# A change to a kernel

A Trainium2 kernel in raw Bass. Each change is traced through the code before it is run; then its result is given, and at the end why.

## The inputs

From the reference program:

~~~python
D_MODEL = 1024
BATCH = 1
SEQ = 256
DEPTH = 1
A_HEADS = 8
A_KV_HEADS = 2
A_HEAD_DIM = 64
IDX_HEADS = 8
IDX_DIM = 64
TOPK_MAX = 256
B_HEADS = 8
B_HEAD_DIM = 64
A_WIDTH = A_HEADS * A_HEAD_DIM
B_WIDTH = B_HEADS * B_HEAD_DIM
MIX_WIDTH = A_WIDTH + B_WIDTH
A_KV_WIDTH = A_KV_HEADS * A_HEAD_DIM
IDX_Q_WIDTH = IDX_HEADS * IDX_DIM
IN_SPLITS = (A_WIDTH, A_KV_WIDTH, A_KV_WIDTH, IDX_Q_WIDTH, IDX_DIM, IDX_HEADS,
             B_WIDTH, B_WIDTH, B_WIDTH, B_HEADS)
IN_COLS = sum(IN_SPLITS)
Q_BLOCK = 128
N_GROUPS = 4
EXPERTS_PER_GROUP = 8
N_EXPERTS = N_GROUPS * EXPERTS_PER_GROUP
TOPK_EXPERT = 2
D_FF_EXPERT = D_MODEL // 4
N_MOD = 6
EPS = 1e-6
HG_HEADS = 4
HG_KDIM = 128
HG_VDIM = 128
HG_WIDTH = HG_HEADS * HG_KDIM
CHUNK = 32
LRU_WIDTH = 512
LRU_BLOCKS = 8
LRU_BLOCK_DIM = LRU_WIDTH // LRU_BLOCKS
CONV_WIDTH = 4
LRU_C = 8.0
D_MIX = HG_WIDTH + LRU_WIDTH
D_IN = 4 * HG_WIDTH + 2 * LRU_WIDTH
D_FF = -(-8 * D_MODEL // (3 * 256)) * 256
def setup_inputs(seed=0):
    out = dict(first_inputs(seed))
    for name, value in second_inputs(seed + 1).items():
        if name != "x":
            out[name + "_2"] = value
    return out
def setup_inputs(seed=0):
    import zlib
    import numpy as np
    out = dict(_drawn_inputs(seed))
    spreads = {}
    factors = {'g_mix': 2.753,
     'g_out_a': 8.0,
     'g_out_b': 8.0,
     'g_ffn': 7.174,
     'b_group': 8.0,
     'b_router': 8.0,
     'g_final': 15.637,
     'mix_norm_w_2': 3.579,
     'hg_norm_w_2': 24.143,
     'lru_ba_2': 55.975,
     'lru_bx_2': 40.81,
     'ffn_norm_w_2': 13.013,
     'final_norm_w_2': 7.468,
     'conv_b_2': 5.985}
    for name, (base, spread) in spreads.items():
        noise = np.random.default_rng([zlib.crc32(name.encode()), seed]).standard_normal(out[name].shape)
        drawn = base * np.exp(spread * noise) if base else spread * noise
        out[name] = __import__('jax').numpy.asarray(drawn.astype(out[name].dtype))
    for name, factor in factors.items():
        out[name] = (out[name] * factor).astype(out[name].dtype)
    return out
~~~

## The kernel

This version passes the check below. Parts that the changes do not touch are left out, as marked.

~~~python
from contextlib import ExitStack
import concourse.bass as bass
from concourse import mybir
F32 = mybir.dt.float32
I32 = mybir.dt.int32
U32 = mybir.dt.uint32
ALU = mybir.AluOpType
ACT = mybir.ActivationFunctionType
AX = mybir.AxisListType
ENG = mybir.EngineType
P = 128
L = 256
BLK = L // P
D = 1024
KT = D // P
EPS = 1e-6
HEADS = 8
# ... lines 18 to 22 left out
GROUPS, PER_GROUP = 4, 8
EXPERTS = GROUPS * PER_GROUP
FE = 256
PAIRS = 2 * L
WIN = 64
WINDOWS = L // WIN
COLS = PAIRS + WIN
# ... lines 30 to 38 left out
BIG = 3.0e38
SLOTS = 4
# ... lines 41 to 52 left out
LATE = ([("expert", e, 3) for e in range(EXPERTS)]
        + [("in2", 0, 1), ("in2", 1, 2), ("in2", 2, 1), ("in2", 3, 2)]
        + [("out2", c, 1) for c in range(2)] + [("ffn", c, 2) for c in range(FFN_N)]
# ... lines 56 to 63 stand in the diff
         + [(kind, c, dmas, n % SLOTS) for n, (kind, c, dmas) in enumerate(LATE)])
SLOT, ARRIVED = {}, {}
_counts = [0] * SLOTS
for _kind, _c, _dmas, _slot in ORDER:
    _counts[_slot] += 16 * _dmas
    SLOT[_kind, _c], ARRIVED[_kind, _c] = _slot, _counts[_slot]
assert EXPERTS % SLOTS == 0
PA_ROWS = {}
PB_ROWS = {}
# ... lines 73 to 81 left out
N_CONST, N_PAR_A, N_PAR, N_WR = 10, 5, 16, 5
# ... lines 83 to 89 left out
def build(nc, x, c, w_ada, b_ada, g_mix, w_in, b_forget, g_out_a, g_out_b, w_out, g_ffn, w_group,
# ... lines 91 to 93 left out
    with ExitStack() as ctx:
        def sb(name, shape, dt=F32):
            return ctx.enter_context(nc.sbuf_tensor(name, shape, dt))
        def sem(name):
            return ctx.enter_context(nc.semaphore(name))
        ring = sb("ring", [P, SLOTS, SLOT_F])
        xT = sb("xT", [P, KT, L])
        hT = sb("hT", [P, KT, L])
        sq = sb("sq", [P, KT, L])
        mixT = sb("mixT", [P, KT, L])
        tok = sb("tok", [P, BLK, D])
        ident = sb("ident", [P, P])
        ones = sb("ones", [P, P])
# ... lines 107 to 109 left out
        mod = sb("mod", [P, 48])
        gains = sb("gains", [P, 2, KT])
        silu_c = sb("silu_c", [P, KT])
        rstd = sb("rstd", [P, 2, L])
        small = sb("small", [P, 64])
        arena = sb("arena", [P, 15760])
        wins_i = sb("wins_i", [1, WINDOWS, EXPERTS + SLOTS], I32)
        flag_i = sb("flag_i", [1, 1], I32)
        idx_u = sb("idx_u", [P, 2, BLK, 8], U32)
        def cut(at, *shape):
            n = 1
            for s in shape:
                n *= s
            v = arena[:, at:at + n]
            if len(shape) == 2:
                v = v.rearrange("p (a b) -> p a b", b=shape[1])
            if len(shape) == 3:
                v = v.rearrange("p (a b c) -> p a b c", b=shape[1], c=shape[2])
            return v
# ... lines 129 to 151 left out
        head_row = cut(11648, HEADS, P)
# ... lines 153 to 161 left out
        xsT = cut(0, KT, COLS)
        xw = cut(4608, 2 * KT, 2 * WIN).rearrange("p (u k) n -> p u k n", u=2)
        y_sb = cut(6656, D)
        act_g = cut(7680, FE)
        act_e = cut(7936, FE)
        put = cut(8192, 2 * BLK, 2, WIN).rearrange("p (u b) h r -> p u b h r", u=2)
        turned = cut(10240, 2, 512)
        rank = cut(11264, BLK, EXPERTS + 2)
        w_all = cut(11332, BLK, EXPERTS + 2)
        pick = cut(9216, BLK, PAIRS)
        col_no = cut(13600, PAIRS)
# ... lines 173 to 180 stand in the diff
        k_ = cut(2048, HG, L)
# ... lines 182 to 200 left out
        tokf = tok[:].rearrange("p b d -> p (b d)")
# ... lines 202 to 215 left out
        def state(ch):
            return tokf[:, (ch - 1) * 512:ch * 512] if ch <= 4 else sqf[:, (ch - 5) * 512:(ch - 4) * 512]
        def piece(at, *shape):
            n = 1
            for v in shape:
                n *= v
# ... lines 222 to 230 stand in the diff
        counts = piece(304, EXPERTS)
# ... lines 232 to 241 stand in the diff
        w_top = piece(494, 2, BLK)
        wins_f = piece(498, EXPERTS)
        most = piece(530, 1)
        lb = small[:, 0:4]
        one_lb = small[:, 4:8]
# ... lines 247 to 255 left out
        tok_std = small[:, 38:40]
        ps = ctx.enter_context(nc.psum_tensor("ps", [P, 8, 512], F32))
        arrived = [sem(f"arrived{i}") for i in range(SLOTS)]
        chunk_used = sem("chunk_used")
# ... lines 260 to 266 left out
        x_there, par_a_there, par_there, wr_there, lru_there = sem("x_there"), sem("par_a_there"), sem("par_there"), sem("wr_there"), sem("lru_there")
        consts_ready = sem("consts_ready")
        pool_step, dve_step, act_step = sem("pool_step"), sem("dve_step"), sem("act_step")
# ... lines 270 to 280 stand in the diff
        forget_abs, forget_ln, log_f_ready = sem("forget_abs"), sem("forget_ln"), sem("log_f_ready")
        cum_done, cum_taken = sem("cum_done"), sem("cum_taken")
        logits_done, logits_taken, logits_ready = sem("logits_done"), sem("logits_taken"), sem("logits_ready")
        probs_ready, diag_ready = sem("probs_ready"), sem("diag_ready")
# ... lines 285 to 291 stand in the diff
        gather_done, gather_taken_a, gather_taken_v = sem("gather_done"), sem("gather_taken_a"), sem("gather_taken_v")
        ki_moved, k_moved = sem("ki_moved"), sem("k_moved")
        pad_ready = sem("pad_ready")
        windows_copied, rows_found = sem("windows_copied"), sem("rows_found")
        gate_up_used = sem("gate_up_used")
        gu_done, silu_done, act_ready = sem("gu_done"), sem("silu_done"), sem("act_ready")
        turn_done, turn_taken, y_taken_a, y_taken_v = sem("turn_done"), sem("turn_taken"), sem("y_taken_a"), sem("y_taken_v")
# ... lines 299 to 451 left out
        def _(pool):
# ... lines 453 to 481 left out
                      allow_small_or_imprecise_dtypes=True).then_inc(consts_ready, 1)
# ... lines 483 to 498 stand in the diff
                for odd in range(2):
# ... lines 500 to 503 left out
        def _(pe):
            def chunk_there(kind, c):
                pe.wait_ge(arrived[SLOT[kind, c]], ARRIVED[kind, c])
            def sum_squares(i, bank, col=0, tiles=range(KT), n=L):
                for k in tiles:
                    last = pe.matmul(ps[:, bank, col:col + n], lhsT=ones[:], rhs=sq[:, k, :],
                                     start=k == tiles[0], stop=k == tiles[-1])
                last.then_inc(ssq_ready, 1)
# ... lines 512 to 573 left out
            def ada_cols(c):
                n, at = ada_width(c) // 2 // P, ada_columns(c)[0]
# ... lines 576 to 581 stand in the diff
            def bank_of_unit():
# ... lines 583 to 767 left out
            def out_a(m):
                w = weights("out", m // 4, KT, 512)
                for k in range(4):
                    last = pe.matmul(ps[:, 4 + m // 2, (m % 2) * L:(m % 2 + 1) * L],
                                     lhsT=w[:, k, (m % 4) * P:(m % 4 + 1) * P], rhs=mixT[:, k, :],
                                     start=m % 2 == 0 and k == 0, stop=k == 3, skip_group_check=True)
                last.then_inc(mo_done, 1)
# ... lines 775 to 790 left out
            def out_part(kind, ch, half, tiles, last_of=None):
                w = weights(kind, ch, KT, 512)
                for m in tiles:
# ... lines 794 to 798 left out
                    if last_of is not None:
                        last.then_inc(mo_done, 1)
                        if m == tiles[-1]:
                            pe.wait_ge(mo_done, last_of)
                            pe.sem_inc(chunk_used, 1)
            pe.wait_ge(std_ready, STD["b"])
            for k in range(4):
                pe.wait_ge(pv_taken, 2 * k + 10)
# ... lines 807 to 853 stand in the diff
                        gu_w, _ = expert_weights(e0 + h)
                        last = pe.matmul(ps[WIN * h:WIN * (h + 1), 0, :].rearrange("p (g n) -> p g n", g=2),
                                         lhsT=xw[:, u, k, WIN * h:WIN * (h + 1)], rhs=gu_w[:, :, k, :],
                                         start=k == 0, stop=k == KT - 1)
                return last
            def turn(u):
                for b in range(BLK):
                    pe.transpose(ps[:, 1, FE + b * P:FE + (b + 1) * P], put[:, u, b].rearrange("p h r -> p (h r)"),
                                 ident[:])
                for f in range(2):
                    last = pe.transpose(ps[:, 1, f * P:(f + 1) * P], act_e[:, f * P:(f + 1) * P], ident[:])
                return last
            def down(e0, u):
                for half in range(2):
                    for k in range(2):
                        for h in range(2):
                            _, dn = expert_weights(e0 + h)
                            at = k * P + WIN * h
                            last = pe.matmul(ps[WIN * h:WIN * (h + 1), 2 + half, :], lhsT=turned[:, u, at:at + WIN],
                                             rhs=dn[:, k, half * 512:(half + 1) * 512], start=k == 0, stop=k == 1)
                return last
            def combine(u, tiles):
                for j in tiles:
# ... lines 877 to 911 stand in the diff
                        with pe.Fori(0, WINDOWS) as w:
                            n = i * (2 * WINDOWS) + w + u * WINDOWS
                            for h in range(2):
                                pe.wait_ge(arrived[e0 + h], i * 48 + ARRIVED["expert", e0 + h])
                            pe.wait_ge(windows_copied, n + 1)
                            gate_up(e0, 0).then_inc(gu_done, 1)
                            pe.wait_ge(act_ready, n + 2)
                            turn(0).then_inc(turn_done, 1)
                            pe.wait_ge(turn_taken, n + 1)
# ... lines 921 to 1106 left out
        def _(act):
# ... lines 1108 to 1119 left out
            def squares(i, src, ready, first, second):
                for half, n in ((0, first), (1, second)):
                    act.wait_ge(ready, n)
                    act.activation(sq[:, 4 * half:4 * half + 4, :], src[:, 4 * half:4 * half + 4, :], ACT.Square
                                   ).then_inc(sq_ready[i], 1)
            def std_of(i, n, bank=6, parts=1):
                act.wait_ge(ssq_ready, SSQ[i])
                act.activation(rstd[:].rearrange("p a t -> p (a t)")[:, 0:parts * L], ps[:, bank, 0:parts * L],
                               ACT.Sqrt, scale=1.0 / n, bias=EPS).then_inc(std_ready, 1)
            def add_shift(i, shift):
                for k in range(KT):
                    act.wait_ge(scaled[i], k + 1)
                    act.activation(hT[:, k, :], hT[:, k, :], ACT.Identity, bias=mod[:, shift + k:shift + k + 1]
                                   ).then_inc(h_ready[i], 1)
# ... lines 1134 to 1150 left out
            for k in (0, 1, 4, 5):
                act.activation(hT[:, k, :], ps[:, 4 + k // 2, (k % 2) * L:(k % 2 + 1) * L], ACT.Identity, bias=mod[:, k:k + 1],
                               scale=gains[:, 0, k:k + 1]).then_inc(h0_a, 1)
# ... lines 1154 to 1169 left out
            def take_row(c):
                act.wait_ge(ada_rows_done, c + 2)
                act.activation(row[:, 0:ada_width(c) // 2], ps[:, 7, 0:ada_width(c) // 2], ACT.Copy).then_inc(row_taken, 1)
# ... lines 1173 to 1177 left out
            load_par_b(("conv_w", conv_w_2[0].rearrange("w n -> (w n)")), ("conv_b", conv_b_2[0]), ("lru_ba", lru_ba_2[0]))
# ... lines 1179 to 1185 stand in the diff
            take(qI[:, 1, :], whole)
# ... lines 1187 to 1189 left out
            def take_values(b, half):
                u = unit.n
                if half:
                    act.wait_ge(tile_ready, u + 1)
                    act.activation(forget[:, 0, 8 * b:8 * b + 8], ps[:, u % 2, 252:260], ACT.Copy).then_inc(bf_taken, 1)
# ... lines 1195 to 1206 left out
            def softmax(p):
                for half in range(2):
# ... lines 1209 to 1212 left out
                    act.activation(prob[:, half, 0:P], logit[:, half, 0:P], ACT.Exp,
                                   bias=neg_max[:, n, 0:1], accum_out=p_sum[:, n, 0:1]).then_inc(act_step, 1)
# ... lines 1215 to 1263 left out
            mixed(6)
# ... lines 1265 to 1293 stand in the diff
                act.wait_ge(gu_done, n + 1)
                if y_sem is chunk_used:
                    act.sem_inc(gate_up_used, 1)
                act.wait_ge(act_ready, n + 1)
                act.activation(act_g, ps[:, 0, 0:FE], ACT.Silu).then_inc(silu_done, 1)
                act.wait_ge(turn_done, n + 1)
                act.activation(turned[:, u, :], ps[:, 1, :], ACT.Copy).then_inc(turn_taken, 1)
# ... lines 1301 to 1414 left out
        def _(ve):
            step = Count()
            def own(k=1):
                ve.wait_ge(dve_step, step.up(k))
            def rstd_of(i, parts=1):
                ve.wait_ge(std_ready, STD[i])
                r = rstd[:].rearrange("p a t -> p (a t)")[:, 0:parts * L]
                ve.reciprocal(r, r).then_inc(dve_step, 1)
                own()
            def scale(i, dst, gain):
                for k in range(KT):
                    ve.scalar_tensor_tensor(dst[:, k, :], xT[:, k, :], gain[:, k:k + 1], rstd[:, 0, :],
                                            ALU.mult, ALU.mult).then_inc(scaled[i], 1)
# ... lines 1428 to 1460 left out
            def ada_steps(c):
                w, part = weights("ada", c, KT, ada_width(c)), ada_part(c)
                ve.wait_ge(arrived[SLOT["ada", c]], ARRIVED["ada", c])
# ... lines 1464 to 1469 left out
                                            ).then_inc(ada_part_ready if k == DVE_K - 1 else dve_step, 1)
# ... lines 1471 to 1476 stand in the diff
            ve.wait_ge(par_tr, 2)
# ... lines 1478 to 1602 left out
            ve.wait_ge(std_ready, STD["a"])
            ve.reciprocal(rstd[:, 0, :], rstd[:, 0, :]).then_inc(dve_step, 1)
            own()
            for i in range(4):
                ve.wait_ge(mo_done, 2 * i + 2)
                ve.tensor_tensor(out_tmp[:, i % 2], ps[:, 4 + i, :].rearrange("p (k t) -> p k t", k=2),
                                 rstd[:, 0, :].unsqueeze(1).broadcast_to([P, 2, L]), ALU.mult).then_inc(dve_step, 1)
                own()
# ... lines 1611 to 1675 stand in the diff
            ve.tensor_tensor(prod, R_one, place.rearrange("p b e -> p (b e)").unsqueeze(1).broadcast_to(
                [P, 2, BLK * EXPERTS]), ALU.mult).then_inc(dve_step, 1)
            own()
            ve.tensor_reduce(cols.rearrange("p c b -> p (c b)"), prod.rearrange("p c (b e) -> p (c b) e", b=BLK),
                             AX.X, ALU.add).then_inc(dve_step, 1)
            own()
# ... lines 1682 to 1687 stand in the diff
                                        ).then_inc(pick_ready, 1)
            for w in range(WINDOWS):
# ... lines 1690 to 1697 stand in the diff
            own()
            ve.reciprocal(w_top[:, 0, :], w_top[:, 0, :]).then_inc(dve_step, 1)
            own()
            ve.tensor_tensor(w_top[:, 1, :], w_top[:, 0, :], e_diff, ALU.mult).then_inc(dve_step, 1)
# ... lines 1702 to 1705 left out
            for ch in range(2):
                for b in range(BLK):
                    ve.scalar_tensor_tensor(w_all[:, b, 0:EXPERTS], R_one[:, ch, b * EXPERTS:(b + 1) * EXPERTS],
# ... lines 1709 to 1728 stand in the diff
            def result():
                ve.tensor_copy(y_sb[:, 512:1024], ps[:, 3, :]).then_inc(y_taken_v, 1)
            def load(lo, n):
# ... lines 1732 to 1744 stand in the diff
                        gated(i * 2 + u)
                        windows(i * 2 + (u + 1), 1 - u, starts[2 * u:2 * u + 2], i * SLOTS + (2 * u + 2), None)
                        ve.wait_ge(chunk_used, i * SLOTS + (2 * u + 2))
                        result()
            with ve.Else():
# ... lines 1750 to 1756 stand in the diff
            for j in range(KT):
                ve.wait_ge(comb_done, j // 2 + 1)
                ve.scalar_tensor_tensor(xT[:, j, :], ps[:, 4 + j // 2, (j % 2) * L:(j % 2 + 1) * L], mod[:, 40 + j:41 + j], xT[:, j, :], ALU.mult,
                                        ALU.add).then_inc(comb_taken, 1)
            for k in range(KT):
                if k % 4 == 0:
                    ve.wait_ge(sq_ready[2], k // 4 + 1)
# ... lines 1764 to 1945 left out
~~~

## The check

Each version is built for the chip and then run in the instruction-level simulator with its race detector on. The run must end, and the outputs must be finite and agree with the reference within bounds. A version can fail by a data race, a semaphore race, a deadlock, NaN or inf, wrong values, a read of memory that it has not written, or a refusal by the build. The simulator fills memory that was never written with NaN and refuses most reads of bytes that still belong to an earlier tile.

## Change 1, to the kernel above

~~~diff
--- before.py
+++ after.py
@@ -56,8 +56,10 @@
         + [("down", c, 1) for c in range(DOWN_N)])
 NUMBER = {(kind, c): n for n, (kind, c, _) in enumerate(LATE)}
 ADA0_OWN = (3, 4, 6)
-STD = {"tok": 1, "b": 2, "a": 3, 1: 4, 3: 5, 2: 6, 4: 7, 6: 8}
-SSQ = {"b": 1, "a": 2, 1: 3, 3: 4, 2: 5, 4: 6, 6: 7}
+STD = {"tok": 1, "b": 2, "a": 3, 3: 4, 2: 5, 4: 6, 6: 7}
+SSQ = {"b": 1, "a": 2, 3: 3, 2: 4, 4: 5, 6: 6}
+GROUP_COLS = 8
+ROUTE_COLS = GROUP_COLS + EXPERTS
 ORDER = ([("ada0", 0, 3, 0), ("ada0", 5, 1, 1), ("ada0", 7, 1, 2), ("in", 0, 1, 3), ("ada", 0, 1, 0), ("in", 1, 1, 1), ("in", 2, 2, 2), ("ada", 1, 1, 0), ("in", 3, 2, 3),
           ("ada", 2, 1, 1), ("ada", 3, 1, 0), ("in", 4, 1, 2), ("ada", 4, 1, 1), ("ada", 5, 1, 0),
           ("out", 0, 1, 1), ("out", 1, 1, 3)]
@@ -173,8 +175,8 @@
         strict = cut(14112, P)
         tmp_cols = cut(14240, PAIRS)
         route = cut(14752, 624)
-        wr = sb("wr", [P, KT, GROUPS + EXPERTS])
-        brow = sb("brow", [1, 8 + GROUPS + EXPERTS])
+        wr = sb("wr", [P, KT, ROUTE_COLS])
+        brow = sb("brow", [1, 8 + ROUTE_COLS])
         n1k = HG * L
         raw_q = cut(0, HG, L)
         f_ = cut(1024, HG, L)
@@ -222,9 +224,10 @@
             v = route[:, at:at + n]
             return v.rearrange("p (a b) -> p a b", b=shape[1]) if len(shape) == 2 else (
                 v.rearrange("p (a b c) -> p a b c", b=shape[1], c=shape[2]) if len(shape) == 3 else v)
-        g8 = piece(0, BLK, 8)
         g_top = piece(16, BLK, 8)
-        e_log = piece(32, BLK, EXPERTS)
+        lg_all = piece(532, BLK, ROUTE_COLS)
+        g8 = lg_all[:, :, 0:GROUP_COLS]
+        e_log = lg_all[:, :, GROUP_COLS:ROUTE_COLS]
         e_top = piece(96, BLK, 8)
         R_one = piece(112, 2, BLK * EXPERTS)
         R_chosen = piece(240, BLK, EXPERTS)
@@ -232,10 +235,16 @@
         upto = piece(336, EXPERTS)
         starts_f = piece(368, EXPERTS)
         place = piece(400, BLK, EXPERTS)
-        g_one = piece(464, BLK, GROUPS)
+        g_exp = piece(464, BLK, GROUPS)
         g_pen = piece(472, BLK, GROUPS)
         cols = piece(480, 2, BLK)
         e_idx = piece(484, BLK, 2)
+        c_tok = cut(12960, ROUTE_COLS)
+        p16 = cut(12928, 16)
+        shift_q = small[:, 52:60]
+        shift_rows = tokf[0:KT, 1920:2048]
+        shift_part = tokf[:, 1920:2048]
+        raw_rows = rstd[:, 1, :]
         g_idx = piece(488, BLK)
         g_sum = piece(490, BLK)
         e_diff = piece(492, BLK)
@@ -270,11 +279,11 @@
         par_tr, par_taken = sem("par_tr"), sem("par_taken")
         xT_tr, xT_ready = sem("xT_tr"), sem("xT_ready")
         silu_c_ready, ada_done, mod_ready = sem("silu_c_ready"), sem("ada_done"), sem("mod_ready")
-        sq_ready = {i: sem(f"sq_ready{i}") for i in (1, 2, 3, 4, 6)}
+        sq_ready = {i: sem(f"sq_ready{i}") for i in (2, 4, 6)}
         ssq_ready = sem("ssq_ready")
         std_ready = sem("std_ready")
-        scaled = {i: sem(f"scaled{i}") for i in range(1, 6)}
-        h_ready = {1: sem("h_ready1")}
+        scaled = {i: sem(f"scaled{i}") for i in range(2, 6)}
+        z_ready, raw_taken, raw_turned, tok_scale = sem("z_ready"), sem("raw_taken"), sem("raw_turned"), sem("tok_scale")
         tile_ready, tile_taken = sem("tile_ready"), sem("tile_taken")
         dots_ready, dots_taken = sem("dots_ready"), sem("dots_taken")
         score_raw, sel_ready = sem("score_raw"), sem("sel_ready")
@@ -285,7 +294,7 @@
         pt_done, pt_taken, pv_done, pv_taken = sem("pt_done"), sem("pt_taken"), sem("pv_done"), sem("pv_taken")
         mix_ready = sem("mix_ready")
         mo_done, mo_taken = sem("mo_done"), sem("mo_taken")
-        route_done, gate_max, gate_exp = sem("route_done"), sem("gate_max"), sem("gate_exp")
+        route_done, gate_max = sem("route_done"), sem("gate_max")
         top_diff, top_exp = sem("top_diff"), sem("top_exp")
         htr_done, htr_taken_a = sem("htr_done"), sem("htr_taken_a")
         choice_ready, rank_done, pick_ready, windows_ready = sem("choice_ready"), sem("rank_done"), sem("pick_ready"), sem("windows_ready")
@@ -483,16 +492,17 @@
             pool.iota(col_no[:], [[1, PAIRS]], base=0, channel_multiplier=0,
                       allow_small_or_imprecise_dtypes=True).then_inc(consts_ready, 1)
             pool.wait_ge(tile_ready, 1)
+            pool.memset(wr[:, :, GROUPS:GROUP_COLS], 0.0).then_inc(pad_ready, 1)
             pool.dma_start(wr[:, :, 0:GROUPS], w_group[0].rearrange("(k p) g -> p k g", p=P)).then_inc(wr_there, 16)
             for g in range(GROUPS):
-                pool.dma_start(wr[:, :, GROUPS + PER_GROUP * g:GROUPS + PER_GROUP * (g + 1)],
+                pool.dma_start(wr[:, :, GROUP_COLS + PER_GROUP * g:GROUP_COLS + PER_GROUP * (g + 1)],
                                w_router[0, g].rearrange("(k p) e -> p k e", p=P)).then_inc(wr_there, 16)
-            pool.wait_ge(mo_taken, KT)
-            pool.memset(xsT[:, :, PAIRS:COLS], 0.0).then_inc(pad_ready, 1)
-            pool.memset(y_sb, 0.0).then_inc(pad_ready, 1)
-            pool.memset(turned[:, 1, :], 0.0).then_inc(pad_ready, 1)
+            pool.wait_ge(mo_taken, 1)
             pool.memset(rank, 0.0).then_inc(pad_ready, 1)
             pool.memset(w_all, 0.0).then_inc(pad_ready, 1)
+            pool.memset(turned[:, 1, 0:8], 0.0).then_inc(pad_ready, 1)
+            pool.memset(xsT[:, :, PAIRS:COLS], 0.0).then_inc(pad_ready, 1)
+            pool.wait_ge(gather_done, KT)
             pool.memset(gate_w[:], 0.0).then_inc(pool_step, 1)
             pool.wait_ge(pool_step, step.up())
             for g, w in enumerate((lru_wa_2, lru_wx_2)):
@@ -576,6 +586,17 @@
                 pe.wait_ge(row_taken, c + 3)
                 for i in range(n):
                     last = pe.matmul(ps[:, 7, at.start + i:at.stop:n], lhsT=row[:, i * P:(i + 1) * P], rhs=both_halves,
+                                     start=True, stop=True)
+                if c == 3:
+                    pe.wait_ge(wr_there, 16 * N_WR)
+                    pe.wait_ge(pad_ready, 1)
+                    pe.transpose(ps[0:KT, 7, 0:P], mod[:, 24:32], ident[:])
+                    for k in range(KT):
+                        last = pe.matmul(ps[0:1, 7, P:P + ROUTE_COLS], lhsT=mod[:, 24 + k:25 + k], rhs=wr[:, k, :],
+                                         start=k == 0, stop=k == KT - 1)
+                if c == 4:
+                    pe.matmul(ps[:, 7, 0:P], lhsT=head_row[0:KT].rearrange("p h c -> p (h c)")[:, 0:HEADS * P:KT], rhs=shift_rows, start=True, stop=True)
+                    last = pe.matmul(ps[:, 7, P:P + ROUTE_COLS], lhsT=ones[0:1, :], rhs=brow[0:1, 8:8 + ROUTE_COLS],
                                      start=True, stop=True)
                 last.then_inc(ada_done, 1)
             unit = Count()
@@ -807,47 +828,50 @@
                 last = pe.matmul(ps[:, 7, 0:L], lhsT=ones[:], rhs=sq[:, k, :], start=k == 0, stop=k == 3)
             last.then_inc(ssq_ready, 1)
             pe.wait_ge(pt_taken, 16)
-            for m in range(KT):
-                if m == 6:
+            def route_part(i):
+                pe.wait_ge(z_ready, 3 * i + 3)
+                for k in (2 * i, 2 * i + 1):
+                    pe.matmul(ps[0:ROUTE_COLS, 4, 0:L], lhsT=wr[:, k, :], rhs=hT[:, k, :], start=k == 0,
+                              stop=k == KT - 1)
+                    last = pe.matmul(ps[64:P, 4, 0:L], lhsT=ones[:, 0:64], rhs=sq[:, k, :], start=k == 0,
+                                     stop=k == KT - 1)
+                if i == 3:
+                    last.then_inc(route_done, 1)
+                for k in (2 * i, 2 * i + 1):
+                    for b in range(BLK):
+                        last = pe.transpose(ps[:, 2 * (k // 4) + b, (k % 4) * P:(k % 4 + 1) * P],
+                                            hT[:, k, b * P:(b + 1) * P], ident[:])
+                if i % 2:
+                    last.then_inc(htr_done, 1)
+            for i in range(4):
+                if i == 3:
                     pe.wait_ge(std_ready, STD["a"])
-                out_a(m)
-            pe.wait_ge(sq_ready[1], 2)
-            sum_squares(1, 6)
-            pe.wait_ge(wr_there, 16 * N_WR)
-            pe.wait_ge(h_ready[1], KT)
-            nr = GROUPS + EXPERTS
-            for b in range(BLK):
-                for k in range(KT):
-                    pe.matmul(ps[:, 4, b * nr:(b + 1) * nr], lhsT=hT[:, k, b * P:(b + 1) * P], rhs=wr[:, k, :],
-                              start=k == 0, stop=False)
-                last = pe.matmul(ps[:, 4, b * nr:(b + 1) * nr], lhsT=ones[0:1, :], rhs=brow[0:1, 8:8 + nr],
-                                 start=False, stop=True)
-            last.then_inc(route_done, 1)
-            pe.wait_ge(mo_taken, KT)
-            for i in range(4):
-                b, half = divmod(i, 2)
-                for k in range(4):
-                    last = pe.transpose(ps[:, i, k * P:(k + 1) * P], hT[:, 4 * half + k, b * P:(b + 1) * P], ident[:])
-                last.then_inc(htr_done, 1)
+                out_a(2 * i)
+                out_a(2 * i + 1)
+                if i:
+                    route_part(i - 1)
+            route_part(3)
+            pe.wait_ge(raw_taken, 2)
+            for b in range(BLK):
+                last = pe.transpose(ps[:, 5, b * 65:b * 65 + 65], raw_rows[0:65, b * P:(b + 1) * P], ident[0:65, 0:65])
+            last.then_inc(raw_turned, 1)
             pe.wait_ge(choice_ready, 1)
-            pe.matmul(ps[:, 5, 0:32], lhsT=strict[:], rhs=R_chosen[:, 0, :], start=True, stop=True)
-            pe.matmul(ps[:, 5, 32:64], lhsT=ones[:], rhs=R_chosen[:, 0, :], start=True, stop=False)
-            pe.matmul(ps[:, 5, 32:64], lhsT=strict[:], rhs=R_chosen[:, 1, :], start=False, stop=True)
-            pe.matmul(ps[:, 5, 64:96], lhsT=ones[:], rhs=R_chosen[:, 0, :], start=True, stop=False)
-            pe.matmul(ps[:, 5, 64:96], lhsT=ones[:], rhs=R_chosen[:, 1, :], start=False,
-                      stop=True).then_inc(rank_done, 1)
-            pe.wait_ge(pick_ready, BLK)
+            chosen = R_chosen.rearrange("p b e -> p (b e)")
+            first = R_chosen[:, 0, :].unsqueeze(1).broadcast_to([P, 2, EXPERTS])
+            pe.matmul(ps[:, 7, 0:64], lhsT=strict[:], rhs=chosen, start=True, stop=False, skip_group_check=True)
+            pe.matmul(ps[:, 7, 32:96], lhsT=ones[:], rhs=first, start=False, stop=False, skip_group_check=True)
+            pe.matmul(ps[:, 7, 64:96], lhsT=ones[:], rhs=R_chosen[:, 1, :], start=False, stop=True,
+                      skip_group_check=True).then_inc(rank_done, 1)
             pe.wait_ge(htr_taken_a, 4)
-            for j in range(KT):
-                if j >= 4:
-                    if j % 2 == 0:
-                        pe.wait_ge(gather_taken_a, (j - 4) // 2 + 1)
-                    else:
-                        pe.wait_ge(gather_taken_v, (j - 4) // 2 + 1)
-                for b in range(BLK):
-                    last = pe.matmul(ps[:, j % 4, :], lhsT=tok[:, b, j * P:(j + 1) * P], rhs=pick[:, b, :],
+            for b in range(BLK):
+                pe.wait_ge(pick_ready, b + 1)
+                for j in range(KT):
+                    if j == KT - 1:
+                        pe.wait_ge(pick_ready, BLK)
+                    last = pe.matmul(ps[:, j, :], lhsT=tok[:, b, j * P:(j + 1) * P], rhs=pick[:, b, :],
                                      start=b == 0, stop=b == BLK - 1)
-                last.then_inc(gather_done, 1)
+                    if b == BLK - 1:
+                        last.then_inc(gather_done, 1)
             def gate_up(e0, u):
                 for k in range(KT):
                     for h in range(2):
@@ -877,35 +901,51 @@
                     last = pe.matmul(ps[:, 4 + j // 2, (j % 2) * L:(j % 2 + 1) * L], lhsT=y_sb[:, j * P:(j + 1) * P],
                                      rhs=turned[:, u, FE:FE + L], start=False, stop=False, skip_group_check=True)
                 return last
-            pe.wait_ge(gather_taken_a, 4)
-            pe.wait_ge(gather_taken_v, 4)
+            def clear_banks():
+                pe.wait_ge(gather_taken_a, 4)
+                pe.wait_ge(gather_taken_v, 4)
+                for j in range(4):
+                    pe.matmul(ps[:, 4 + j, 0:8], lhsT=ones[:], rhs=turned[:, 1, 0:8], start=True, stop=False,
+                              skip_group_check=True)
+            def weights_there(e0, round_):
+                for h in range(2):
+                    pe.wait_ge(arrived[e0 + h], round_ * 48 + ARRIVED["expert", e0 + h])
+            def next_pair(n, u, round_):
+                e0 = 2 * u
+                pe.wait_ge(windows_copied, n + 1)
+                weights_there(e0, round_)
+                gate_up(e0, u).then_inc(gu_done, 1)
+                pe.wait_ge(y_taken_a, n + 1)
+                pe.wait_ge(y_taken_v, n + 1)
+                combine(1 - u, range(0, 5))
+                pe.wait_ge(act_ready, n + 2)
+                turn(u).then_inc(turn_done, 1)
+                combine(1 - u, range(5, KT))
+                pe.wait_ge(turn_taken, n + 1)
+                down(e0, u).then_inc(chunk_used, 2)
+            pe.wait_ge(windows_ready, 2)
             pe.wait_ge(pad_ready, 5)
-            pe.wait_ge(windows_ready, 2)
-            for j in range(4):
-                pe.matmul(ps[:, 4 + j, :], lhsT=ones[:], rhs=turned[:, 1, :], start=True, stop=False,
-                          skip_group_check=True)
             too_many = pe.value_load(flag_i[0:1, 0:1], min_val=0, max_val=1)
             with pe.If(too_many < 1):
-                with pe.Fori(0, EXPERTS // SLOTS) as i:
-                    for u in range(2):
-                        e0, n = 2 * u, i * 2 + u
-                        pe.wait_ge(windows_copied, n + 1)
-                        for h in range(2):
-                            pe.wait_ge(arrived[e0 + h], i * 48 + ARRIVED["expert", e0 + h])
-                        gate_up(e0, u).then_inc(gu_done, 1)
-                        pe.wait_ge(y_taken_a, n + 1)
-                        pe.wait_ge(y_taken_v, n + 1)
-                        combine(1 - u, range(0, 5))
-                        pe.wait_ge(act_ready, n + 2)
-                        turn(u).then_inc(turn_done, 1)
-                        combine(1 - u, range(5, KT))
-                        pe.wait_ge(turn_taken, n + 1)
-                        down(e0, u).then_inc(chunk_used, 2)
+                pe.wait_ge(gather_taken_a, 4)
+                pe.wait_ge(windows_copied, 1)
+                weights_there(0, 0)
+                gate_up(0, 0).then_inc(gu_done, 1)
+                clear_banks()
+                pe.wait_ge(act_ready, 2)
+                turn(0).then_inc(turn_done, 1)
+                pe.wait_ge(turn_taken, 1)
+                down(0, 0).then_inc(chunk_used, 2)
+                with pe.Fori(0, EXPERTS // SLOTS - 1) as i:
+                    next_pair(i * 2 + 1, 1, i)
+                    next_pair(i * 2 + 2, 0, i + 1)
+                next_pair(EXPERTS // 2 - 1, 1, EXPERTS // SLOTS - 1)
                 pe.wait_ge(y_taken_a, EXPERTS // 2 + 1)
                 pe.wait_ge(y_taken_v, EXPERTS // 2 + 1)
                 for bank in range(4):
                     combine(1, (2 * bank, 2 * bank + 1)).then_inc(comb_done, 1)
             with pe.Else():
+                clear_banks()
                 with pe.Fori(0, EXPERTS // SLOTS) as i:
                     for u in range(2):
                         e0 = 2 * u
@@ -1179,7 +1219,7 @@
             take(qI[:, 3, :], whole)
             load_par_b(("lru_bx", lru_bx_2[0]), ("lru_a", lru_a_2[0]))
             act.dma_start(brow[0:1, 8:8 + GROUPS], b_group).then_inc(par_there, 16)
-            act.dma_start(brow[0:1, 8 + GROUPS:8 + GROUPS + EXPERTS], b_router.rearrange("o g e -> o (g e)")
+            act.dma_start(brow[0:1, 8 + GROUP_COLS:8 + ROUTE_COLS], b_router.rearrange("o g e -> o (g e)")
                           ).then_inc(par_there, 16)
             take(qI[:, 0, :], whole)
             relu_dots(2, 0)
@@ -1265,29 +1305,37 @@
             turned_probs(7)
             mixed(7)
             group_std(1, 0)
-            squares(1, xT, mo_taken, 4, 8)
-            std_of(1, D)
             act.wait_ge(mod_ready, ADA_N + 2)
-            add_shift(1, 24)
             for i in range(4):
-                b, half = divmod(i, 2)
-                act.wait_ge(htr_done, i + 1)
+                for k in (2 * i, 2 * i + 1):
+                    act.wait_ge(mo_taken, k + 1)
+                    act.activation(hT[:, k, :], xT[:, k, :], ACT.Copy, scale=gains[:, 1, k:k + 1]).then_inc(z_ready, 1)
+                act.activation(sq[:, 2 * i:2 * i + 2, :], xT[:, 2 * i:2 * i + 2, :], ACT.Square).then_inc(z_ready, 1)
+            act.wait_ge(route_done, 1)
+            act.activation(raw_rows[64:65, :], ps[64:65, 4, 0:L], ACT.Sqrt, scale=1.0 / D, bias=EPS).then_inc(raw_taken, 1)
+            act.wait_ge(tok_scale, 1)
+            for i in range(4):
+                half, b = divmod(i, 2)
+                act.wait_ge(htr_done, half + 1)
                 act.activation(tok[:, b, :].rearrange("t (j p) -> t j p", j=KT)[:, :, 64 * half:64 * half + 64],
-                               ps[:, i, :].rearrange("t (p j) -> t j p", j=KT), ACT.Copy).then_inc(htr_taken_a, 1)
+                               ps[:, i, :].rearrange("t (p j) -> t j p", j=KT), ACT.Copy, scale=tok_std[:, b:b + 1]
+                               ).then_inc(htr_taken_a, 1)
             act.wait_ge(gate_max, 1)
             for b in range(BLK):
-                act.activation(g_pen[:, b, :], g8[:, b, 0:GROUPS], ACT.Exp, bias=w_top[:, 0, b:b + 1],
-                               accum_out=g_sum[:, b:b + 1]).then_inc(gate_exp, 1)
+                act.activation(g_exp[:, b, :], g8[:, b, 0:GROUPS], ACT.Exp, bias=w_top[:, 0, b:b + 1],
+                               accum_out=g_sum[:, b:b + 1]).then_inc(act_step, 1)
             act.wait_ge(top_diff, 1)
             act.activation(e_diff, e_diff, ACT.Exp).then_inc(top_exp, 1)
-            for j in range(0, KT, 2):
-                act.wait_ge(gather_done, j + 1)
-                act.activation(xsT[:, j, 0:PAIRS], ps[:, j % 4, :], ACT.Copy).then_inc(gather_taken_a, 1)
             act.wait_ge(lru_par, 2)
             act.activation(t8, t8, ACT.Exp).then_inc(lru_par_a, 1)
             act.activation(t4, t4, ACT.Exp).then_inc(lru_par_a, 1)
             act.wait_ge(lru_par_a, 2)
             act.activation(t4, t4, ACT.Ln, bias=1.0).then_inc(lru_par_a, 1)
+            act.activation(g_exp, g_exp, ACT.Silu).then_inc(act_step, 1)
+            for j in range(0, KT, 2):
+                act.wait_ge(gather_done, j + 1)
+                act.activation(xsT[:, j, 0:PAIRS], ps[:, j, :], ACT.Identity, bias=shift_q[:, j:j + 1]
+                               ).then_inc(gather_taken_a, 1)
             act.wait_ge(windows_ready, 2)
             too_many = act.value_load(flag_i[0:1, 0:1], min_val=0, max_val=1)
             def pair_act(n, u, y_sem, y_count):
@@ -1471,6 +1519,25 @@
             def add_bias(c):
                 at, m = ada_columns(c)
                 ve.wait_ge(ada_done, c + 2)
+                if c == 3:
+                    ve.wait_ge(par_there, 16 * N_PAR)
+                    ve.memset(brow[0:1, 8 + GROUPS:8 + GROUP_COLS], 0.0).then_inc(dve_step, 1)
+                    own()
+                    ve.tensor_tensor(brow[0:1, 8:8 + ROUTE_COLS], ps[0:1, 7, P:P + ROUTE_COLS], brow[0:1, 8:8 + ROUTE_COLS],
+                                     ALU.add).then_inc(dve_step, 1)
+                    ve.tensor_copy(shift_rows, ps[0:KT, 7, 0:P]).then_inc(dve_step, 1)
+                    ve.tensor_reduce(p16, ident[:].rearrange("p (k a) -> p a k", a=16), AX.X, ALU.add).then_inc(dve_step, 1)
+                    own(3)
+                if c == 4:
+                    ve.tensor_copy(c_tok, ps[:, 7, P:P + ROUTE_COLS]).then_inc(dve_step, 1)
+                    ve.tensor_tensor(shift_part.rearrange("p (a j) -> p a j", j=KT),
+                                     ps[:, 7, 0:P].rearrange("p (a j) -> p a j", j=KT),
+                                     p16.unsqueeze(2).broadcast_to([P, 16, KT]), ALU.mult).then_inc(dve_step, 1)
+                    own(2)
+                    ve.memset(c_tok[:, GROUPS:GROUP_COLS], -BIG).then_inc(dve_step, 1)
+                    ve.tensor_reduce(shift_q, shift_part.rearrange("p (a j) -> p j a", j=KT), AX.X, ALU.add
+                                     ).then_inc(dve_step, 1)
+                    own(2)
                 ve.tensor_tensor(mod[:, m], ps[:, 7, at], parA[:, b_lo + m.start:b_lo + m.stop], ALU.add
                                  ).then_inc(mod_ready, 1)
             ada_steps(0)
@@ -1611,65 +1678,57 @@
                 for m in (2 * i, 2 * i + 1):
                     ve.scalar_tensor_tensor(xT[:, m, :], out_tmp[:, i % 2, m % 2, :], mod[:, 16 + m:17 + m], xT[:, m, :],
                                             ALU.mult, ALU.add).then_inc(mo_taken, 1)
-            rstd_of(1)
-            scale(1, hT, gains[:, 1, :])
-            nr = GROUPS + EXPERTS
-            ve.memset(g8, -BIG).then_inc(dve_step, 1)
-            own()
             ve.wait_ge(route_done, 1)
-            logit_r = ps[:, 4, 0:BLK * nr].rearrange("p (b n) -> p b n", b=BLK)
-            ve.tensor_copy(g8[:, :, 0:GROUPS], logit_r[:, :, 0:GROUPS]).then_inc(dve_step, 1)
-            ve.tensor_copy(e_log, logit_r[:, :, GROUPS:nr]).then_inc(dve_step, 1)
+            ve.tensor_copy(raw_rows[0:ROUTE_COLS, :], ps[0:ROUTE_COLS, 4, 0:L]).then_inc(raw_taken, 1)
+            ve.wait_ge(raw_turned, 1)
+            by_token = ps[:, 5, 0:BLK * 65].rearrange("p (b n) -> p b n", b=BLK)
+            ve.reciprocal(tok_std, by_token[:, :, 64]).then_inc(tok_scale, 1)
+            ve.wait_ge(tok_scale, 1)
+            for b in range(BLK):
+                ve.scalar_tensor_tensor(lg_all[:, b, :], by_token[:, b, 0:ROUTE_COLS], tok_std[:, b:b + 1], c_tok, ALU.mult,
+                                        ALU.add).then_inc(dve_step, 1)
             own(2)
             for b in range(BLK):
                 ve.max(g_top[:, b, :], g8[:, b, :]).then_inc(dve_step, 1)
             own(2)
+            for b in range(BLK):
+                ve.max_index(idx_u[:, 0, b, :], g_top[:, b, :], g8[:, b, :]).then_inc(dve_step, 1)
             ve.tensor_scalar(w_top[:, 0, :], g_top[:, :, 0], -1.0, None, ALU.mult).then_inc(gate_max, 1)
-            for b in range(BLK):
-                ve.max_index(idx_u[:, 0, b, :], g_top[:, b, :], g8[:, b, :]).then_inc(dve_step, 1)
             own(2)
             ve.tensor_copy(g_idx, idx_u[:, 0, :, 0]).then_inc(dve_step, 1)
             own()
             for b in range(BLK):
-                ve.tensor_scalar(g_one[:, b, :], col_no[:, 0:GROUPS], g_idx[:, b:b + 1], None, ALU.is_equal
+                ve.tensor_scalar(g_pen[:, b, :], col_no[:, 0:GROUPS], g_idx[:, b:b + 1], -BIG, ALU.not_equal, ALU.mult
                                  ).then_inc(dve_step, 1)
             own(2)
-            ve.wait_ge(gate_exp, 2)
-            ve.tensor_scalar(g_pen, g_one, -1.0, BIG, ALU.add, ALU.mult).then_inc(dve_step, 1)
-            one = g_one.rearrange("p b g -> p (b g)").unsqueeze(2).broadcast_to([P, BLK * GROUPS, PER_GROUP])
-            pen = g_pen.rearrange("p b g -> p (b g)").unsqueeze(2).broadcast_to([P, BLK * GROUPS, PER_GROUP])
-            e_3d = e_log.rearrange("p b (g e) -> p (b g) e", g=GROUPS)
-            ve.tensor_tensor(e_3d, e_3d, one, ALU.mult).then_inc(dve_step, 1)
+            for b in range(BLK):
+                e_3d = e_log[:, b, :].rearrange("p (g e) -> p g e", g=GROUPS)
+                ve.tensor_tensor(e_3d, e_3d, g_pen[:, b, :].unsqueeze(2).broadcast_to([P, GROUPS, PER_GROUP]), ALU.add
+                                 ).then_inc(dve_step, 1)
             own(2)
-            ve.tensor_tensor(e_3d, e_3d, pen, ALU.add).then_inc(dve_step, 1)
-            own()
             for b in range(BLK):
                 ve.max(e_top[:, b, :], e_log[:, b, :]).then_inc(dve_step, 1)
             own(2)
+            for b in range(BLK):
+                ve.max_index(idx_u[:, 1, b, :], e_top[:, b, :], e_log[:, b, :]).then_inc(dve_step, 1)
             ve.tensor_tensor(e_diff, e_top[:, :, 1], e_top[:, :, 0], ALU.subtract).then_inc(top_diff, 1)
-            for b in range(BLK):
-                ve.max_index(idx_u[:, 1, b, :], e_top[:, b, :], e_log[:, b, :]).then_inc(dve_step, 1)
             own(2)
             ve.tensor_copy(e_idx, idx_u[:, 1, :, 0:2]).then_inc(dve_step, 1)
             own()
+            shape = [P, BLK, EXPERTS]
             for ch in range(2):
-                for b in range(BLK):
-                    ve.tensor_scalar(R_one[:, ch, b * EXPERTS:(b + 1) * EXPERTS], col_no[:, 0:EXPERTS],
-                                     e_idx[:, b, ch:ch + 1], None, ALU.is_equal).then_inc(dve_step, 1)
-            own(4)
+                ve.tensor_tensor(R_one[:, ch, :].rearrange("p (b e) -> p b e", b=BLK),
+                                 col_no[:, 0:EXPERTS].unsqueeze(1).broadcast_to(shape),
+                                 e_idx[:, :, ch].unsqueeze(2).broadcast_to(shape), ALU.is_equal).then_inc(dve_step, 1)
+            own(2)
             ve.tensor_tensor(R_chosen.rearrange("p b e -> p (b e)"), R_one[:, 0, :], R_one[:, 1, :], ALU.add
                              ).then_inc(choice_ready, 1)
             ve.wait_ge(rank_done, 1)
-            ve.wait_ge(pad_ready, 5)
-            ve.tensor_copy(rank[:, :, 0:EXPERTS], ps[:, 5, 0:64].rearrange("p (b e) -> p b e", b=BLK)
-                           ).then_inc(dve_step, 1)
-            ve.tensor_copy(counts, ps[:, 5, 64:96]).then_inc(dve_step, 1)
-            own(2)
-            ve.tensor_tensor_scan(upto, ones[:, 0:EXPERTS], counts, 0.0, ALU.mult, ALU.add).then_inc(dve_step, 1)
-            own()
-            ve.tensor_tensor(starts_f, upto, counts, ALU.subtract).then_inc(dve_step, 1)
-            own()
-            ve.tensor_tensor(place, ps[:, 5, 0:64].rearrange("p (b e) -> p b e", b=BLK),
+            ve.tensor_tensor_scan(upto, ones[:, 0:EXPERTS], ps[:, 7, 64:96], 0.0, ALU.mult, ALU.add).then_inc(dve_step, 1)
+            own()
+            ve.tensor_tensor(starts_f, upto, ps[:, 7, 64:96], ALU.subtract).then_inc(dve_step, 1)
+            own()
+            ve.tensor_tensor(place, ps[:, 7, 0:64].rearrange("p (b e) -> p b e", b=BLK),
                              starts_f.unsqueeze(1).broadcast_to([P, BLK, EXPERTS]), ALU.add).then_inc(dve_step, 1)
             own()
             prod = tmp_cols[:, 0:2 * BLK * EXPERTS].rearrange("p (c n) -> p c n", c=2)
@@ -1682,6 +1741,10 @@
             for b in range(BLK):
                 if b:
                     ve.wait_ge(pick_ready, b)
+                    ve.wait_ge(pad_ready, 5)
+                    ve.tensor_copy(rank[:, :, 0:EXPERTS], ps[:, 7, 0:64].rearrange("p (b e) -> p b e", b=BLK)
+                                   ).then_inc(dve_step, 1)
+                    own()
                 ve.tensor_scalar(tmp_cols, col_no, cols[:, 1, b:b + 1], None, ALU.is_equal).then_inc(dve_step, 1)
                 own()
                 ve.scalar_tensor_tensor(pick[:, b, :], col_no, cols[:, 0, b:b + 1], tmp_cols, ALU.is_equal, ALU.add
@@ -1690,8 +1753,10 @@
                 ve.tensor_scalar(wins_i[0:1, w, 0:EXPERTS], starts_f[0:1, :], float(w * WIN), float(PAIRS), ALU.add, ALU.min
                                  ).then_inc(dve_step, 1)
             ve.memset(wins_i[0:1, :, EXPERTS:], 0).then_inc(dve_step, 1)
+            ve.tensor_tensor(counts, upto, starts_f, ALU.subtract).then_inc(dve_step, 1)
+            own(WINDOWS + 2)
             ve.tensor_reduce(most, counts, AX.X, ALU.max).then_inc(dve_step, 1)
-            own(WINDOWS + 2)
+            own()
             ve.tensor_scalar(flag_i[0:1, 0:1], most[0:1, :], float(WIN), None, ALU.is_gt).then_inc(windows_ready, 2)
             ve.wait_ge(top_exp, 1)
             ve.scalar_tensor_tensor(w_top[:, 0, :], e_diff, 1.0, g_sum, ALU.add, ALU.mult).then_inc(dve_step, 1)
@@ -1709,20 +1774,22 @@
                                             w_top[:, ch, b:b + 1], w_all[:, b, 0:EXPERTS], ALU.mult, ALU.add
                                             ).then_inc(dve_step, 1)
                 own(2)
-            for j in range(1, KT, 2):
-                ve.wait_ge(gather_done, j + 1)
-                ve.tensor_copy(xsT[:, j, 0:PAIRS], ps[:, j % 4, :]).then_inc(gather_taken_v, 1)
-            def windows(n, u, starts, e, w):
-                for h in range(2):
-                    ve.tensor_copy(xw[:, u, :, h * WIN:(h + 1) * WIN], xsT[:, :, bass.ds(starts[h], WIN)])
+            def put_rows(n, u, e, w):
                 shape = [P, BLK, 2, WIN]
                 rows = (col_no[:, 0:WIN] if w is None else col_no[:, bass.ds(w * WIN, WIN)])
                 ve.tensor_tensor(put[:, u], rows.unsqueeze(1).unsqueeze(1).broadcast_to(shape),
                                  rank[:, :, bass.ds(e, 2)].unsqueeze(3).broadcast_to(shape), ALU.is_equal
                                  ).then_inc(rows_found, 1)
                 ve.wait_ge(rows_found, n + 1)
-                ve.tensor_tensor(put[:, u], put[:, u], w_all[:, :, bass.ds(e, 2)].unsqueeze(3).broadcast_to(shape),
-                                 ALU.mult).then_inc(windows_copied, 1)
+                return ve.tensor_tensor(put[:, u], put[:, u],
+                                        w_all[:, :, bass.ds(e, 2)].unsqueeze(3).broadcast_to(shape), ALU.mult)
+            def copies(u, starts):
+                for h in range(2):
+                    i = ve.tensor_copy(xw[:, u, :, h * WIN:(h + 1) * WIN], xsT[:, :, bass.ds(starts[h], WIN)])
+                return i
+            def windows(n, u, starts, e, w):
+                copies(u, starts)
+                put_rows(n, u, e, w).then_inc(windows_copied, 1)
             def gated(n):
                 ve.wait_ge(silu_done, n + 1)
                 ve.tensor_tensor(act_e, act_g, ps[:, 0, FE:2 * FE], ALU.mult).then_inc(act_ready, 1)
@@ -1732,13 +1799,20 @@
                 return nc.values_load_multi_w_load_instructions(
                     wins_i[:].rearrange("o w e -> o (w e)")[0:1, bass.ds(lo, n)], engines=(ENG.DVE,), min_val=0,
                     max_val=PAIRS)[1]
+            put_rows(0, 0, 0, None).then_inc(dve_step, 1)
+            too_many = ve.value_load(flag_i[0:1, 0:1], min_val=0, max_val=1)
+            starts = load(0, 2)
+            for j in range(1, KT, 2):
+                ve.wait_ge(gather_done, j + 1)
+                ve.tensor_scalar(xsT[:, j, 0:PAIRS], ps[:, j, :], shift_q[:, j:j + 1], None, ALU.add
+                                 ).then_inc(gather_taken_v, 1)
             ve.wait_ge(gather_taken_v, 4)
             ve.wait_ge(gather_taken_a, 4)
-            too_many = ve.value_load(flag_i[0:1, 0:1], min_val=0, max_val=1)
+            ve.wait_ge(pad_ready, 5)
             ve.sem_inc(y_taken_v, 1)
             ve.sem_inc(act_ready, 1)
             with ve.If(too_many < 1):
-                windows(0, 0, load(0, 2), 0, None)
+                copies(0, starts).then_inc(windows_copied, 1)
                 with ve.Fori(0, EXPERTS // SLOTS) as i:
                     starts = load(i * SLOTS + 2, SLOTS)
                     for u in range(2):
@@ -1750,7 +1824,7 @@
                 with ve.Fori(0, EXPERTS // 2) as i:
                     with ve.Fori(0, WINDOWS) as w:
                         n = i * WINDOWS + w
-                        windows(n, 0, load(w * (EXPERTS + SLOTS) + i * 2, 2), i * 2, w)
+                        windows(n + 1, 0, load(w * (EXPERTS + SLOTS) + i * 2, 2), i * 2, w)
                         gated(n)
                         ve.wait_ge(w_y_done, n + 1)
                         result()
~~~

### Trace

1. Hunks in order.
- STD/SSQ renumbered without entry 1. GROUP_COLS=8, ROUTE_COLS=40.
- `wr` [128,8,40], `brow` [1,48].
- Route pieces: `lg_all` at 532, `g8`/`e_log` as views, `g_exp`, `c_tok`, `p16`, `shift_q` in `small`, `shift_rows`/`shift_part` in `tok`, `raw_rows` in `rstd`.
- Semaphores: `z_ready`, `raw_taken`, `raw_turned`, `tok_scale` added; `gate_exp`, `h_ready` gone.
- Pool: memsets reordered, `mo_taken` threshold 8 to 1, `gate_w` after `gather_done` 8.
- PE ada chunks 3 and 4: bank 7 columns 0:168.
- PE routing: bank 4; transposes to banks 0-3 and 5; rank in bank 7; gather in banks 0-7; expert loop peeled.
- ACT: `z_ready` work, scaled evacuations, Silu on `g_exp`, gather with bias.
- DVE: `add_bias` extras, new routing, rank copy moved, `put_rows`/`copies` split, first `put_rows` hoisted.

2. Spaces. `lg_all` is 2*40=80 at 532, ending at 612 of 624; `most` is at 530. No overlap. `c_tok` covers 12960..13000 and `p16` covers 12928..12944. `head_row` ends at 12672 and `col_no` starts at 13600. Other users of that gap and of `small` 52:60 are left out.

3. Ada chunk 3: do the bank 7 writes destroy the ada result? The transpose covers columns 0:128 on partitions 0:8, and the row product covers 128:168. `ada_columns` is left out, so whether `at` avoids them cannot be read. The selector algebra does work: `head_row` column 8i picks row i//16, `p16` keeps a == p mod 16, and the reduction gives shift[8p+j]. That matches the permuted `tok` layout "t (j p)".

4. Can route parts overwrite an output not yet taken? `route_part(0)` waits `z_ready` 3. ACT issues those after `mo_taken` 1 and 2, so bank 4 has been read. The logits take partitions 0:40 and the square sums 64:128, different quadrants, so each `start` clears only its own bits. The last part waits `z_ready` 12, and ACT makes 3 per i, 12 in all. `sq` is overwritten only after `mo_taken`, which follows `STD["a"]`; its old reader is done.

5. Transpose of `raw_rows[0:65]`. Rows 0:40 come from DVE and row 64 from ACT, total `raw_taken` 2. Rows 40:64 are not written here. Their contents depend on an earlier write of `rstd[:, 1, :]`, which is left out. The result is 65 columns per block in bank 5, 130 columns in all. All `mo_taken` come before the DVE write that feeds it, so bank 5 is free.

6. Logits. `c_tok` has -BIG in 4:8 and the padded `wr` columns are zero, so `g8` has -BIG padding. `g_pen` is not_equal times -BIG, giving 0 for the chosen group. `e_log` becomes about -3e38 elsewhere, finite. `g_sum` is read after `top_exp` 1, and ACT completes its FIFO queue through that instruction, which covers that read; the removed `gate_exp` wait stood before DVE's write of `g_pen`, which the Exp no longer writes (it writes `g_exp`).

7. Rank in bank 7. The first matmul sets 0:64. The second accumulates on 32:64 and overwrites 64:96, whose bits were cleared. The third adds block 1 to 64:96. Block 1 rank gets strict*R1 + ones*R0, and the counts get both. Correct.

8. Gather. Bank 7 is overwritten at b=0, j=7 only after `pick_ready` 2. DVE issued the rank copy and its `own()` before the second pick, so the read is finished. Banks 0-3 wait `htr_taken_a` 4. `gather_done` reaches 8 without any evacuation, so Pool's new wait and ACT's earlier `lru_par` wait form no printed cycle.

9. Pads: five increments in order `wr`, `rank`, `w_all`, `turned`, `xsT`. The `xsT` memset now follows `mo_taken` 1 only. The place of `out_tmp` is left out.

10. Peeled expert loop. Pair 0: `windows_copied` 1, `gu_done` 1, `act_ready` 2 (1 from `sem_inc`, 1 from `gated(0)`). `clear_banks` clears bits of whole banks 4-7 using eight columns, and later combines overwrite then add. Trip i=0 runs n=1 and n=2; i=3 gives 7 and 8; i=6 gives 13 and 14; the tail gives 15. Weight rounds match e0. `y_sb` is first read in pair 1, after `y_taken` 2, so dropping its memset is safe.

11. DVE windows numbering. `put_rows(0,...)` lifts `rows_found` to 1. The loop then calls `windows(1)`, which waits 2, up to `windows(16)`, which waits 17. In Else, `windows(n + 1)` waits n+2. Both agree. `put[:,0]` is read by `turn(0)` after `act_ready` 2, which is later on the DVE FIFO.

12. Does DVE's own counter stay balanced? `own(k)` waits `dve_step >= step.up(k)`, a running total. Increments against `own` in the changed lines:
- chunk 3: 1/1, 3/3; chunk 4: 2/2, 2/2.
- `lg_all` 2/2, `max` 2/2, `max_index` 2/2, `g_idx` 1/1, `g_pen` 2/2, `e_3d` 2/2, `max` 2/2, `max_index` 2/2, `e_idx` 1/1, `R_one` 2/2.
- scan, starts, place, 1/1 each; rank copy 1/1; `tmp_cols` 1/1 per b.
- windows: 4+1+1 against `own(WINDOWS + 2)`=6; `most` 1/1.
- `w_all` 2/2 per ch.
- `put_rows(0, 0, 0, None).then_inc(dve_step, 1)`: 1 against nothing.
No `own` follows in the printed lines up to 1764. The removed blocks (rstd_of(1), memset, copies, penalties) were balanced themselves, so nothing compensates.

13. What does the surplus do? Let the counted total be c and the real one c+1. The next single-step idiom is `ve.reciprocal(r, r).then_inc(dve_step, 1)` then `own()`, which waits c+1. That value is already present from `put_rows`, so the wait passes before the reciprocal finishes. `scale` then reads `rstd[:, 0, :]` with nothing ordering it. The Trainium skill's VectorE page says that the DRAIN does not make a same-engine read-after-write safe. STD keeps entries 2, 3, 4 and 6, and `rstd_of` and `scaled` stay, so such calls follow in the left-out second half, which the diff does not touch. Every later `own` is one short.

14. Does ACT show the same thing? `act_step` gains three unwaited increments. Whether ACT waits on it after softmax is left out. The in-place Silu on `g_exp` is covered by `lru_par_a` 2, which a later ACT instruction raises.

15. Weighing. Values, banks and thresholds on the printed path hold. The strongest fault is the uncounted `dve_step` increment: each later self-wait is satisfied one instruction early, so a dependent DVE read follows its writer unordered. The calls that meet it are left out, which leaves some doubt. `rstd` rows 40:64 and the earlier `xsT` memset are weaker possibilities. The forecast is a data race in the second half.

Verdict before the run: it fails with a data race (chance of passing: 32 in 100).

### Result

The version failed with a data race.

~~~text
RaceCondition: Single-core race (core 0)
READ(arena) without proper synchronization with prior op WRITE(arena) which is DVE instruction #422, but this READ is only synchronized with DVE instructions through #421.
Prior Instruction I-3918 : DVE TensorScalarPtr wait:S[sq_ready2]>=1 out=[dt.float32@arena_set+14864:[[15760, 128], [1, 256]]] in=[dt.float32@sq_set:[[2048, 128], [1, 256]], dt.float32@small_set+40:[[64, 128], [1, 1]]] op0=AluOpType.mult reverse0=False op1=AluOpType.bypass reverse1=False apply_transpose=False is_tensor_scalar_addr=False is_scalar_tensor_tensor=False is_tensor_tensor_scan=False negate_second_output=False  update:S[dve_step]++1
Current Instruction I-3920 : DVE TensorScalarPtr wait:S[dve_step]>=158 out=[dt.float32@arena_set+14864:[[15760, 128], [1, 256]]] in=[dt.float32@sq_set+256:[[2048, 128], [1, 256]], dt.float32@small_set+41:[[64, 128], [1, 1]], dt.float32@arena_set+14864:[[15760, 128], [1, 256]]] op0=AluOpType.mult reverse0=False op1=AluOpType.add reverse1=False apply_transpose=False is_tensor_scalar_addr=False is_scalar_tensor_tensor=True is_tensor_tensor_scan=False negate_second_output=False  update:S[dve_step]++1
~~~

## Trying a fix

Steps 12 and 13 found it. `put_rows(0, 0, 0, None).then_inc(dve_step, 1)` is never counted, so I-3920's `dve_step` wait for 158 does not cover I-3918's arena write, #422; 159 was needed. An `own()` supplies the count. Step 14's three uncounted `act_step` increments get `gate_exp`.

~~~diff
--- before.py
+++ after.py
@@ -295,5 +295,5 @@
         mix_ready = sem("mix_ready")
         mo_done, mo_taken = sem("mo_done"), sem("mo_taken")
-        route_done, gate_max = sem("route_done"), sem("gate_max")
+        route_done, gate_max, gate_exp = sem("route_done"), sem("gate_max"), sem("gate_exp")
         top_diff, top_exp = sem("top_diff"), sem("top_exp")
         htr_done, htr_taken_a = sem("htr_done"), sem("htr_taken_a")
@@ -1324,5 +1324,5 @@
             for b in range(BLK):
                 act.activation(g_exp[:, b, :], g8[:, b, 0:GROUPS], ACT.Exp, bias=w_top[:, 0, b:b + 1],
-                               accum_out=g_sum[:, b:b + 1]).then_inc(act_step, 1)
+                               accum_out=g_sum[:, b:b + 1]).then_inc(gate_exp, 1)
             act.wait_ge(top_diff, 1)
             act.activation(e_diff, e_diff, ACT.Exp).then_inc(top_exp, 1)
@@ -1332,5 +1332,6 @@
             act.wait_ge(lru_par_a, 2)
             act.activation(t4, t4, ACT.Ln, bias=1.0).then_inc(lru_par_a, 1)
-            act.activation(g_exp, g_exp, ACT.Silu).then_inc(act_step, 1)
+            act.wait_ge(gate_exp, 2)
+            act.activation(g_exp, g_exp, ACT.Silu).then_inc(gate_exp, 1)
             for j in range(0, KT, 2):
                 act.wait_ge(gather_done, j + 1)
@@ -1801,4 +1802,5 @@
                     max_val=PAIRS)[1]
             put_rows(0, 0, 0, None).then_inc(dve_step, 1)
+            own()
             too_many = ve.value_load(flag_i[0:1, 0:1], min_val=0, max_val=1)
             starts = load(0, 2)
~~~

The new `own()` stands before the branch, runs once and raises the counted total by one, so each later self-wait again includes its own writer. The `gate_exp` wait for 2 follows both exponentials on the same queue and cannot block. One semaphore is added where the change removed five and added four. What remains is a fault that the first stop hid, such as the earlier `xsT` memset or left-out code; since the run had reached the second half, a pass is likely. Chance of passing: 86 in 100.

The patched version passed the check.

The pass confirms that the counted `own()` closes the reported race. The `act_step` part was a guess at left-out ACT lines and no run tested it alone; moving the increments to `gate_exp` takes no printed order away. The patched version was not run on a chip. The patch cures the fault and keeps the hoist, but DVE now waits for `put_rows` before its loads; any straight-line place from there to the `If` would also count it.

## Why change 1 failed

The code's counter decides: `own` waits on a running total, `ve.wait_ge(dve_step, step.up(k))`, so one uncounted increment lets each later `own()` pass one counted instruction early. Before the change this second multiply ended in `.then_inc(windows_copied, 1)` inside `windows`, so `dve_step` and `step` stayed equal.

Whether a chip is exposed at the reported pair is open (not run): that pair is full width, while the VectorE page measured tails and [P,1] operands.

The trace in hindsight. The forecast was right, and by the real cause. Step 12 decided it: "1 against nothing"; recounted, the other printed increments match their `own` calls.

Step 13 is false in part. Step 13 says "The next single-step idiom is `ve.reciprocal(r, r).then_inc(dve_step, 1)`" and names `rstd`. The pair that the check reported is on `arena`, and its writer waits on `sq_ready2`.

The result settles the doubt that step 15 kept about the left-out calls: no left-out `own()` absorbs the surplus before this pair. The patched version keeps the lines of the weaker doubts, `raw_rows[0:65]` in step 5 and the earlier `xsT` memset in step 9, and the check accepted them. Step 14's doubt stays open, since the patched version moved those increments to `gate_exp`.

Steps 2, 3, 5, 9, 13 and 14 rested partly on left-out lines.

To carry over. When an instruction is moved or split and its increment goes to a semaphore that waits read as a running total, include that increment in the running total before a later wait relies on it. Until it is counted, one surplus increment lets every later wait on that total pass one counted instruction early.
